# A change to a kernel

A Trainium2 kernel in raw Bass. Each change is traced through the code before it is run; then its result is given, and at the end why.

## The inputs

From the reference program:

~~~python
D_MODEL = 2048
BATCH = 1
SEQ = 256
DEPTH = 1
DA_HEADS = 4
DA_HD = 64
DA_W = DA_HEADS * 2 * DA_HD
SW_HEADS = 8
SW_KV = 2
SW_HD = 64
WINDOW = 128
SW_QW = SW_HEADS * SW_HD
SW_KW = SW_KV * SW_HD
MB_HEADS = 8
MB_HD = 64
MB_W = MB_HEADS * MB_HD
MB_BLOCK = 256
MB_TOPK = 3
MB_CHUNK = 32
Q_BLOCK = 128
N_BUCKETS = 32
MAX_DIST = 128
N_ATT_HEADS = DA_HEADS + SW_HEADS + MB_HEADS
N_BRANCH = 3
IN_W = 3 * DA_W + SW_QW + 2 * SW_KW + 3 * MB_W + N_BRANCH * D_MODEL
D_FF = 5632
CONV_W = 3
EPS = 1e-6
DEPTH_2 = 2
SB_HEADS = 8
SB_HEAD_DIM = 128
SB_WIDTH = SB_HEADS * SB_HEAD_DIM
POOL_WINDOWS = (2, 4, 8, 16)
POOL_GROUPS = len(POOL_WINDOWS)
POOL_WIDTH = D_MODEL - SB_WIDTH
POOL_GROUP_DIM = POOL_WIDTH // POOL_GROUPS
MIX_WIDTH = SB_WIDTH + POOL_WIDTH
EVEN_IN = 4 * SB_WIDTH + 2 * POOL_WIDTH
BLOCK_Q = 128
RWKV_HEAD_DIM = 64
RWKV_HEADS = D_MODEL // RWKV_HEAD_DIM
DECAY_LORA = 96
ICLR_LORA = 96
GN_EPS = 64e-5
L2_EPS = 1e-12
LN_EPS = 1e-5
N_EVEN = (DEPTH_2 + 1) // 2
def setup_inputs(seed=0):
    out = dict(first_inputs(seed))
    for name, value in second_inputs(seed + 1).items():
        if name != "x":
            out[name + "_2"] = value
    return out
def setup_inputs(seed=0):
    import zlib
    import numpy as np
    out = dict(_drawn_inputs(seed))
    spreads = {}
    factors = {'diff_subln_g': 3.129,
     'sinks': 5.254,
     'post_mix_g': 2.949,
     'pre_ffn_g': 3.091,
     'post_ffn_g': 4.315,
     'conv_b': 2.994,
     'od_w1_2': 8.0,
     'od_w2_2': 8.0,
     'od_a0_2': 7.562,
     'od_k_k_2': 23.03,
     'od_k_a_2': 4.981,
     'od_gn_w_2': 6.75,
     'od_gn_b_2': 25.304}
    for name, (base, spread) in spreads.items():
        noise = np.random.default_rng([zlib.crc32(name.encode()), seed]).standard_normal(out[name].shape)
        drawn = base * np.exp(spread * noise) if base else spread * noise
        out[name] = __import__('jax').numpy.asarray(drawn.astype(out[name].dtype))
    for name, factor in factors.items():
        out[name] = (out[name] * factor).astype(out[name].dtype)
    return out
~~~

## The kernel

This version passes the check below. Parts that the changes do not touch are left out, as marked.

~~~python
import math
from contextlib import ExitStack
import numpy as np
import concourse.bass as bass
from concourse import mybir
F32 = mybir.dt.float32
F32R = mybir.dt.float32r
ALU = mybir.AluOpType
ACT = mybir.ActivationFunctionType
AX = mybir.AxisListType
D = 2048
KT = D // 128
S = 256
D_FF = 5632
FT_TILES = D_FF // 128
PANEL = 512
EPS = 1e-6
LN_EPS = 1e-5
GN_EPS = 64e-5
NEG = -1e30
N_BUCKETS = 32
MAX_DIST = 128
N_HEADS_1 = 20
ALPHA = 4 ** 0.25
POOL_WINDOWS = (2, 4, 8, 16)
LORA = 96
def bucket_rows():
    i = np.arange(384)
    dist = 255 - i
    n = np.maximum(dist, 0)
    half = N_BUCKETS // 2
    nf = np.maximum(n, 1).astype(np.float32)
    large = half + (np.log(nf / np.float32(half)) / np.float32(math.log(MAX_DIST / half))
                    * np.float32(N_BUCKETS - half)).astype(np.int32)
    bucket = np.where(n < half, n, np.minimum(large, N_BUCKETS - 1))
    rows = np.zeros((128, 384), np.float32)
    rows[bucket, i] = 1.0
    rows[:32, dist < 0] = 0.0
    rows[32] = dist < 0
    rows[33] = dist >= 128
    return rows
def constant_tables():
    r = np.arange(128)
    eye = np.eye(128, dtype=np.float32)
    flip = eye[::-1].copy()
    marks = np.zeros((128, 20), np.float32)
    marks[32] = NEG
    marks[33, 4:12] = NEG
# ... lines 49 to 68 stand in the diff
    t["halves"] = sel
    return t
TABLE_WIDTHS = {}
def table_layout():
    at, out = 0, {}
    for name, a in constant_tables().items():
        out[name] = (at, a.shape[1])
        at += a.shape[1]
    return out, at
class Job:
    def __init__(self, name, weights, panels, chunks, stationary, looped):
        self.name, self.panels, self.chunks = name, panels, chunks
        self.weights = weights
        self.stationary = stationary
        self.looped = looped
        self.g0 = self.p0 = 0
    def place(self, g0, p0):
        self.g0, self.p0 = g0, p0
        return g0 + self.panels * self.chunks, p0 + self.panels
def build(nc, a, segments="ABCD"):
    ctx = ExitStack()
    tables, table_cols = table_layout()
    KB = 1024
    BASE = 16512
    PH = 87
    def at(name, shape, dt, kb):
        return nc.alloc_sbuf_tensor_at(name, shape, dt, offset=BASE + int(kb * KB))
    semaphores = {}
    def sem(name):
        if name not in semaphores:
            semaphores[name] = ctx.enter_context(nc.semaphore(name))
        return semaphores[name]
    def dram(name, shape):
        return nc.dram_tensor(name, shape, F32, kind="Internal").ap()
    def table(name):
        c, w = tables[name]
        return a["tables"][:, c:c + w]
    raw = [at(f"raw{i}", [128, 4, PANEL], F32, 8 * i) for i in range(4)]
    wh = [at(f"w_high{i}", [128, 4, PANEL], F32R, 32 + 8 * i) for i in range(2)]
    wl = [at(f"w_low{i}", [128, 4, PANEL], F32R, 48 + 8 * i) for i in range(2)]
    X = at("X", [128, 2, D], F32, 64)
    ident = at("ident", [128, 128], F32, 80)
    gains = at("gains", [128, 128], F32, 80.5)
    conv = at("conv", [128, 4, 88], F32, 81)
    stat = at("stat", [128, 128], F32, 82.5)
    nstat = at("nstat", [128, 96], F32, 83)
    small = at("small", [128, 128], F32, 83.5)
    vec_in = at("vec_in", [128, 128], F32, 84)
    conv_in = at("conv_in", [88, 4, 128], F32, 84.5)
    PS = [ctx.enter_context(nc.psum_tensor(f"bank{i}", [128, 512], F32)) for i in range(8)]
    jobs = []
    plan = {}
    def add_job(name, weights, panels, chunks, stationary, looped):
        j = Job(name, weights, panels, chunks, stationary, looped)
        g, p = (jobs[-1].g0 + jobs[-1].panels * jobs[-1].chunks,
                jobs[-1].p0 + jobs[-1].panels) if jobs else (0, 0)
        j.place(g, p)
        jobs.append(j)
        plan[name] = j
    def kview(w):
        return w.rearrange("(k p) n -> p k n", p=128)
    def chunk_of(g):
        for j in jobs:
            if g < j.g0 + j.panels * j.chunks:
                return j, (g - j.g0) // j.chunks, (g - j.g0) % j.chunks
        return None, 0, 0
    def width_of(g):
        j, p, _ = chunk_of(g)
        return 0 if j is None else j.weights(p)[3]
    def load_weights(sp):
        for j in jobs:
            def one(p, g, c, wait=True, slot=0):
                w, k0, col, width = j.weights(p)
                if wait:
                    sp.wait_ge(sem("w_low_made"), g - 3)
                sp.dma_start(raw[slot][:, :, 0:width],
                             w[:, k0 + 4 * c:k0 + 4 * c + 4, bass.ds(col, width)]
                             ).then_inc(sem(f"raw_loaded{slot}"), 16)
            if not j.looped:
                for p in range(j.panels):
# ... lines 149 to 154 left out
            else:
                first = 0
                if j.g0 == 0:
# ... lines 158 to 161 left out
                    first = 1
                with sp.Fori(first, j.panels // j.looped) as i:
# ... lines 164 to 289 left out
    class Turn:
        count = high = 0
        def __init__(self, tiles, split):
            self.tiles, self.split = tiles, split
            self.first, self.first_high = Turn.count, Turn.high
# ... lines 295 to 297 left out
    def turn_pe(pe, turn, src, ready):
        for n in range(turn.tiles // 2):
            m = turn.first + n
# ... lines 301 to 303 left out
            for k in range(2):
                for t in range(2):
                    tr = pe.transpose(PS[4 + m % 4][:, 256 * k + 128 * t:256 * k + 128 * t + 128],
                                      src(2 * n + k, t), ident[:, :])
            tr.then_inc(sem("turned"), 1)
    def turn_high(act, turn, out, scale=None):
        for n in range(turn.tiles // 2):
            m = turn.first + n
# ... lines 312 to 320 left out
    def turn_low(vec, turn, hi, lo, scale=None):
        for n in range(turn.tiles // 2):
            m = turn.first + n
# ... lines 324 to 337 left out
    def turned_ready(pe, turn):
        def ready(c, k):
            if c is None:
                pe.wait_ge(sem("turned_read"), turn.first + turn.tiles // 2)
            elif k % 2 == 0:
                pe.wait_ge(sem("turned_read"), turn.first + 2 * c + k // 2 + 1)
        return ready
    class Root:
        count = 0
        def __init__(self, col, width, n, eps):
            self.at = slice(col, col + width)
            self.n, self.eps = n, eps
            self.first = Root.count
# ... lines 351 to 355 left out
    def root_act(act, r):
        act.wait_ge(sem("mean_made"), r.first + 1)
        act.activation(stat[:, r.at], stat[:, r.at], ACT.Sqrt).then_inc(sem("root_made"), 1)
    def root_vec_2(vec, r):
        vec.wait_ge(sem("root_made"), r.first + 1)
        vec.reciprocal(stat[:, r.at], stat[:, r.at]).then_inc(sem("inverse_made"), 1)
        vec.wait_ge(sem("inverse_made"), r.first + 1)
    def square_sums(act, src, cols, junk, ready):
        ready()
        for t in range(2):
            op = act.activation(junk[:, t, :] if junk.shape[1] == 2 else junk[:, 0, :], src(t), ACT.Square,
# ... lines 367 to 375 left out
    def start_act(act):
        act.dma_start(X[:, :, :], XR).then_inc(sem("x_loaded"), 16)
        act.dma_start(ident[:, :], table("ident")).then_inc(sem("start_loaded"), 16)
# ... lines 379 to 458 left out
    def a_pool(gp):
        gp.dma_start(flip[:, :], table("flip")).then_inc(sem("a_loaded"), 16)
        gp.dma_start(tab[0:32, :], a["rel_bias_table"]).then_inc(sem("a_loaded"), 16)
        gp.dma_start(tab[32:34, :], table("marks")[32:34, :]).then_inc(sem("a_loaded"), 16)
        gp.dma_start(buckets[:, :], table("buckets")[0:34, :]).then_inc(sem("a_loaded"), 16)
# ... lines 464 to 470 left out
        for h in range(20):
            if h >= 4:
                gp.wait_ge(sem("scores"), last_use[h - 4] + 1)
            for q, (c, w) in enumerate(((0, 128), (128, 256))):
                src = bass.AP(tensor=bias_rows.tensor, offset=384 * h + 128 * (1 - q), ap=[[1, 128], [1, w]])
                gp.dma_start(FB[h % 4][:, c:c + w], src).then_inc(sem(f"bias_loaded{h % 4}"), 16)
# ... lines 477 to 490 left out
    def a_pe(pe):
# ... lines 492 to 502 left out
        for i in range(len(U) + 2):
            if i < len(U):
# ... lines 505 to 507 left out
                if i == 0:
                    pe.wait_ge(sem("turned_read"), TA_f.first + 11)
# ... lines 510 to 543 left out
        run_pe(pe, plan["branches"], lambda c, k: pe.wait_ge(sem("turned_read"), TA_y.first + 6) if k == 0 else None)
# ... lines 545 to 605 left out
    def a_vec(vec):
# ... lines 607 to 630 left out
        for n in range(11):
            vec.wait_ge(sem("turned"), TA_f.first + n + 1)
            q = n in (0, 1, 4, 5, 7, 8)
            m = TA_f.first + n
# ... lines 635 to 637 left out
        for i in range(len(U) + 2):
# ... lines 639 to 649 left out
            if i >= 2:
# ... lines 651 to 667 left out
                for t in range(2):
                    src, r = bank[:, 128 * t:128 * t + w], small[:, 64 + 2 * n + t:65 + 2 * n + t]
                    if kind == "a" and half == 0:
                        op = vec.tensor_scalar(TM[:, t, :], src, r, None, ALU.mult)
                    elif kind == "a":
                        op = vec.scalar_tensor_tensor(out=PJ[:, t, oc:oc + w], in0=src, scalar=r, in1=TM[:, t, :],
                                                      op0=ALU.mult, op1=ALU.add)
                    else:
                        op = vec.tensor_scalar(PJ[:, t, oc:oc + w], src, r, None, ALU.mult)
# ... lines 677 to 754 left out
    def b_pe(pe):
# ... lines 756 to 758 left out
        def turn_up(i, q, first=False):
            pe.wait_ge(sem("acc_free"), i * 2 + (j.p0 + q + 3))
            for b in range(2):
                if not first:
# ... lines 763 to 845 left out
    def b_vec(vec):
# ... lines 847 to 856 left out
        def taps(i, q, free):
            if free:
                vec.wait_ge(sem("last_tap"), i * 4 + (2 * q - 2))
            src = conv[:, :, bass.ds(i * 4 + 44 * q, 4)]
            vec.tensor_copy(CW[:, q, :, :], src).then_inc(sem("taps_ready"), 1)
            vec.wait_ge(sem("taps_ready"), i * 2 + (q + 1))
        def older_taps(i, q):
            for b in range(2):
                vec.wait_ge(sem("last_tap"), i * 4 + (2 * q + b + 1))
                for k in range(2):
                    f = 2 * b + k
                    for lag in (1, 2):
                        src = PS[4 + 2 * q + b][:, 256 * k:256 * k + 256 - lag]
                        c = CV[q][:, f, lag:256]
                        op = vec.scalar_tensor_tensor(out=c, in0=src, scalar=CW[:, q, 2 - lag, f:f + 1], in1=c,
# ... lines 872 to 926 left out
    before = at("c_before", [128, 128], F32, PH + 116)
    hidden = at("c_hidden", [128, 128], F32, PH + 116.5)
# ... lines 929 to 946 left out
    def c_pool(gp):
        c_ready(gp)
        for g in range(4):
            gp.dma_start(pools[:, g, 0:256], table(f"pool{g}a")).then_inc(sem("c_loaded"), 16)
            gp.dma_start(pools[:, g, 256:384], table(f"pool{g}b")).then_inc(sem("c_loaded"), 16)
        gp.dma_start(prow[:, :], a["ev_pool_scale_2"][0].partition_broadcast(128)).then_inc(sem("c_loaded"), 16)
        gp.dma_start(suffix[:, :], table("suffix")).then_inc(sem("c_loaded"), 16)
        gp.dma_start(m_ones[:, :], table("minus_ones")).then_inc(sem("c_loaded"), 16)
        gp.dma_start(before[:, :], table("before")).then_inc(sem("c_loaded"), 16)
        gp.dma_start(hidden[:, :], table("hidden")).then_inc(sem("c_loaded"), 16)
# ... lines 957 to 963 left out
    def c_pe(pe):
# ... lines 965 to 969 left out
        pe.wait_ge(sem("turned_read"), TC_f.first + 8)
        pe.wait_ge(sem("c_loaded"), 16 * 13)
        for i in range(8 + 2):
# ... lines 973 to 980 left out
            if 1 <= i <= 8:
# ... lines 982 to 985 left out
                pe.matmul(diagonal(bank[:, 0:384]), ident[:, :], hidden[:, :].unsqueeze(1).to_broadcast([128, 2, 128]),
# ... lines 987 to 1050 left out
    def c_vec(vec):
        turn_low(vec, TC_x, ch, cl)
        run_vec(vec, plan["even_in"])
        for n in range(8):
            m = TC_f.first + n
# ... lines 1056 to 1060 left out
        mask = before[:, :].unsqueeze(1).to_broadcast([128, 2, 128])
# ... lines 1062 to 1087 left out
            vec.tensor_tensor(m, m, PC[:, :, 5120 + 256 * g:5120 + 256 * g + 256], ALU.mult).then_inc(sem("mixed_made"), 1)
        turn_low(vec, TC_m, ch, cl)
        run_vec(vec, plan["even_out"])
        norm_vec(vec, YC, LN, "c_norm_loaded", plan["even_out"], "even_normed", 0)
    NORMS = {}
    def norm_act(act, n):
        n = n if "C" in segments else 0
        act.wait_ge(sem("variance_ready"), n + 1)
        act.activation(nstat[:, 94:96], nstat[:, 94:96], ACT.Sqrt).then_inc(sem("deviation_made"), 1)
    def norm_vec(vec, y, rows, loaded, job, done, n):
        n = n if "C" in segments else 0
        steps = [9 * n]
        def step(op):
            steps[0] += 1
            op.then_inc(sem("norm_step"), 1)
        def behind(k=0):
            vec.wait_ge(sem("norm_step"), steps[0] - k)
        vec.wait_ge(sem("acc_free"), job.p0 + job.panels + 2)
        for t in range(2):
            step(vec.scalar_tensor_tensor(out=X[:, t, :], in0=X[:, t, :], scalar=ALPHA, in1=y[:, t, :],
                                          op0=ALU.mult, op1=ALU.add))
        for t in range(2):
            behind(1) if t == 0 else behind(0)
            for c in range(4):
                op = vec.bn_stats(small[:, 24 * t + 6 * c:24 * t + 6 * c + 6], X[:, t, PANEL * c:PANEL * c + PANEL])
        step(op)
        behind()
        for t in range(2):
            op = vec.bn_aggr(small[:, 48 + 2 * t:50 + 2 * t],
                             small[:, 24 * t:24 * t + 24])
        step(op)
        behind()
        vec.tensor_scalar(nstat[:, 94:96], small[:, 49:52:2], LN_EPS, None, ALU.add).then_inc(sem("variance_ready"), 1)
        vec.wait_ge(sem("deviation_made"), n + 1)
        step(vec.reciprocal(small[:, 52:54], nstat[:, 94:96]))
        behind()
        for t in range(2):
            step(vec.tensor_scalar(X[:, t, :], X[:, t, :], small[:, 48 + 2 * t:49 + 2 * t], small[:, 52 + t:53 + t],
                                   ALU.subtract, ALU.mult))
        vec.wait_ge(sem(loaded), 32)
        for i, f in enumerate((ALU.mult, ALU.add)):
            for t in range(2):
                behind(1 if i == 0 or t == 0 else 0)
                op = vec.tensor_tensor(X[:, t, :], X[:, t, :], rows[:, i, :], f)
                if i == 0:
                    step(op)
                else:
                    op.then_inc(sem(done), 1)
    segs["B"] = (b_pe, b_act, b_vec, b_pool)
    segs["C"] = (c_pe, c_act, c_vec, c_pool)
    xT = at("d_x", [128, KT, S], F32, PH)
    xx = at("d_shift", [128, KT, S], F32, PH + 16)
    MT = at("d_mixed", [128, KT, S], F32, PH + 32)
    dh = [at(f"d_high{i}", [128, KT, S], F32R, PH + 48 + 32 * i) for i in range(2)]
    dl = [at(f"d_low{i}", [128, KT, S], F32R, PH + 64 + 32 * i) for i in range(2)]
    DS = [at(f"d_staged{i}", [128, 2, PANEL], F32, PH + 112 + 4 * i) for i in range(2)]
    LW = [at(f"d_lora_in{i}", [128, KT, LORA], F32, PH + 80 + 6 * i) for i in range(2)]
    TH = at("d_lora", [LORA, 2, S], F32, 84)
    GW = 256
    GROUPS = D // GW
    RKVG = [[at(f"d_{n}{i}", [128, 2, GW], F32, (PH, PH + 8, 0)[i] + 2 * k) for k, n in enumerate("rkvg")]
            for i in range(3)]
    ROWS = [at(f"d_rows{i}", [128, 5, GW], F32, PH + 16 + 5 * i) for i in range(2)]
    GN_ROWS = [at(f"d_norm_rows_of{i}", [128, 2, GW], F32, (PH + 26, PH + 28, 8)[i]) for i in range(3)]
    ROW_NAMES = ("od_w0_2", "od_a0_2", "od_k_k_2", "od_k_a_2", "od_r_k_2", "od_gn_w_2", "od_gn_b_2")
    W0, A0, KK, KA, RK, GNW, GNB = range(7)
    W2 = [at(f"d_lora_out{i}", [LORA, 2, GW], F32, PH + 30 + 2 * i) for i in range(2)]
    KH = [at(f"d_key{i}", [128, 2, GW], F32, PH + 34 + 2 * i) for i in range(2)]
    NEG_B = [at(f"d_minus_b{i}", [128, 2, GW], F32, PH + 38 + 2 * i) for i in range(2)]
    FR = [at(f"d_feature_rows{i}", [128, 4, 512], F32, PH + 42 + 8 * i) for i in range(2)]
    MBK = [at(f"d_products{i}", [128, 2, 2, 4, 256], F32, (PH + 58, 16)[i]) for i in range(2)]
    MB, MK = [[[MBK[i][:, kind, t, :, :] for t in range(2)] for i in range(2)] for kind in range(2)]
    tk, tw, ta, tq, tr, te, tn, tb = [at(f"d_t{i}", [128, 2, GW], F32, PH + 74 + 2 * i) for i in range(8)]
    XI = [at(f"d_inverse{t}", [128, 4, 128], F32, PH + 90 + 2 * t) for t in range(2)]
    XT = [[at(f"d_inverse_turned{i}{t}", [128, 4, 128], F32, (PH + 94, 10)[i] + 2 * t) for t in range(2)]
          for i in range(2)]
    YI = [at(f"d_step{t}", [128, 4, 128], F32, PH + 98 + 2 * t) for t in range(2)]
    DR = [at(f"d_right{t}", [128, 4, 64], F32, PH + 102 + t) for t in range(2)]
    SA = [at(f"d_removed{t}", [128, 4, 64], F32, PH + 104 + t) for t in range(2)]
    OO = at("d_o", [128, 2, GW], F32, PH + 106)
# ... lines 1168 to 1178 stand in the diff
    ol = at("d_o_low", [128, KT, S], F32R, PH + 58)
    YD = at("d_out", [128, 2, D], F32, PH)
    LD = at("d_norm_rows", [128, 2, D], F32, PH + 16)
    x_kept2 = dram("x_kept2", [S, D])
    XKEPT2 = x_kept2.rearrange("(t p) d -> p t d", p=128)
    kept = dram("rkvg", [4, S, D])
    C = math.exp(-0.5)
    if "D" in segments:
        for n, (name, w) in enumerate((("r", "od_w_r_2"), ("k", "od_w_k_2"), ("v", "od_w_v_2"), ("g", "od_w_g_2"))):
            wv = kview(a[w][0])
            add_job("odd_" + name, (lambda wv: lambda p: (wv, 0, PANEL * p, PANEL))(wv), 4, 4,
                    (lambda n: lambda p, c: (dh[n % 2], dl[n % 2], 4 * c))(n), 0)
        w_oo = kview(a["od_w_o_2"][0])
        add_job("odd_out", lambda p: (w_oo, 0, PANEL * p, PANEL), 4, 4, lambda p, c: (oh, ol, 4 * c), 0)
        TD_x, TD_o = Turn(16, False), Turn(16, True)
    STEPS = {
        "prep_pe": ["lora", "sums", "turn0", "turn1", "turn2", "turn3"],
        "prep_act": ["sigmoids", "squares", "root", "growth", "state_decay", "before", "turned0", "turned1", "turned2",
                     "turned3"],
        "prep_pool": ["kk", "u", "r", "k", "rk", "rkr"],
        "prep_vec": ["lora_w", "lora_a", "norm_sum", "norm_floor", "norm_inverse", "kk", "a1", "k_new", "cs_before",
                     "b", "a", "bonus_sum"],
        "score_pe": [str(j) for j in range(8)],
        "score_vec": [str(j) for j in range(8)],
        "level_pe": ["0Y0", "0Y1"] + [f"{k}{s}{t}" for k in range(1, 7) for s in "YZ" for t in range(2)],
        "level_vec": [f"0{s}{t}" for t in range(2) for s in "YX"] + [
            x for k in range(1, 7) for x in (f"{k}Y0", f"{k}Y1", *([f"{k}X0"] if k < 6 else []), f"{k}T0",
                                             *([f"{k}X1"] if k < 6 else []), f"{k}T1")],
        "level_pool": ["m0", "T0", "m1", "T1"],
        "state_pe": ["d0", "s0", "u", "o0", "d1", "s1", "o1"],
        "state_act": ["d0", "s0", "d1", "s1", "o"],
        "state_vec": ["u0", "u1"],
        "post_act": ["silu", "squares", "root"],
        "post_vec": ["sum", "mean", "centre", "var", "eps", "inverse", "norm"],
        "post_pool": ["bonus", "gain", "bias", "with_bonus", "out"],
    }
    def mark(section, step, n):
        return n * len(STEPS[section]) + (STEPS[section].index(step) + 1)
    def await_step(eng, section, step, n):
        eng.wait_ge(sem(section), mark(section, step, n))
    def by_head(x):
        return x[:, :, :].rearrange("p t (h e) -> p (t h) e", e=64)
    def wide(col, n=64):
        return col.unsqueeze(2).to_broadcast([128, 8, n])
    def row(n, i):
        r = ROWS[n % 2][:, i, :] if i < GNW else GN_ROWS[n % 3][:, i - GNW, :]
        return r.unsqueeze(1).to_broadcast([128, 2, GW])
    def group_loads(sp):
        for par in range(2):
            sp.wait_ge(sem(f"rkvg_stored{par}"), 16 * 8)
        sp.wait_ge(sem("w_low_made"), plan["odd_out"].g0 + 2)
        for n in range(GROUPS):
            if n >= 3:
                await_step(sp, "post_pool", "out", n - 3)
            for k in range(4):
                sp.dma_start(RKVG[n % 3][k][:, :, :],
                             kept[k].rearrange("(t p) d -> p t d", p=128)[:, :, GW * n:GW * n + GW]
                             ).then_inc(sem(f"group_loaded{n % 3}"), 16)
            if n >= 2:
                await_step(sp, "prep_vec", "bonus_sum", n - 2)
            for k, name in enumerate(ROW_NAMES):
                src = a[name][0].rearrange("h e -> (h e)") if name == "od_r_k_2" else a[name][0]
                sp.dma_start(ROWS[n % 2][:, k, :] if k < GNW else GN_ROWS[n % 3][:, k - GNW, :], src[GW * n:GW * n + GW].partition_broadcast(128)
                             ).then_inc(sem(f"group_loaded{n % 3}"), 16)
            if n >= 2:
                await_step(sp, "prep_pe", "lora", n - 2)
            for k, name in enumerate(("od_w2_2", "od_a2_2")):
                sp.dma_start(W2[n % 2][:, k, :], a[name][0][:, GW * n:GW * n + GW]
                             ).then_inc(sem(f"group_loaded{n % 3}"), 16)
    def loaded(eng, n):
        eng.wait_ge(sem(f"group_loaded{n % 3}"), 16 * 13 * (n // 3 + 1))
    def prep_pe(pe, n, part):
        par = n % 2
        if part == 1:
            loaded(pe, n)
            if n >= 1:
                await_step(pe, "score_vec", "7", n - 1)
            for i in range(2):
                for t in range(2):
                    mm = pe.matmul(PS[6 + i][:, GW * t:GW * t + GW], TH[:, i, 128 * t:128 * t + 128], W2[n % 2][:, i, :],
                                   start=True, stop=True)
            mm.then_inc(sem("prep_pe"), 1)
        if part == 2:
            await_step(pe, "prep_act", "sigmoids", n)
            for t in range(2):
                pe.matmul(PS[6][:, GW * t:GW * t + GW], centred[:, :], tw[:, t, :], start=True, stop=True)
            for p in range(2):
                pe.matmul(PS[7][:, p:p + 1], tw[:, 0, 128 * p:128 * p + 128], halves[:, 0:1], start=True, stop=False)
                mm = pe.matmul(PS[7][:, p:p + 1], tw[:, 1, 128 * p:128 * p + 128], halves[:, 1:2], start=False, stop=True)
            mm.then_inc(sem("prep_pe"), 1)
        if part in (5, 6):
# ... lines 1270 to 1273 left out
            for j in (0, 1) if part == 5 else (2, 3):
# ... lines 1275 to 1277 left out
                for q, src in enumerate((tq, tr, NEG_B[par], KH[par])):
                    tr_ = pe.transpose(PS[6 + j % 2][:, 128 * q:128 * q + 128], src[:, t, 128 * p:128 * p + 128],
# ... lines 1280 to 1327 left out
    def prep_vec(vec, n, part):
# ... lines 1329 to 1332 left out
        if part == 1:
            await_step(vec, "prep_pe", "lora", n)
            for i, dst in enumerate((tw, ta)):
                inc(vec.tensor_tensor(dst[:, :, :], PS[6 + i][:, :].rearrange("p (t n) -> p t n", t=2), row(n, W0 + i),
# ... lines 1337 to 1358 left out
        if part == 4:
            await_step(vec, "prep_act", "before", n)
# ... lines 1361 to 1377 left out
    def score_vec(vec, n, parts=range(8)):
        for j in parts:
            t, p, h = score_parts()[j]
            await_step(vec, "score_pe", str(j), n)
            vec.tensor_tensor(MBK[n % 2][:, :, t, 2 * p + h, :], PS[6 + h][:, :].rearrange("p (m s) -> p m s", m=2),
                              both[:, :].unsqueeze(1).to_broadcast([128, 2, 256]), ALU.mult
# ... lines 1384 to 1388 left out
    def level_pe(pe, n, k, stage):
        inc = lambda op: op.then_inc(sem("level_pe"), 1)
        for t in range(2):
# ... lines 1392 to 1401 left out
            else:
                await_step(pe, "level_vec", f"{k}Y{t}", n)
                if k == 1:
                    await_step(pe, "level_pool", f"T{t}", n)
                else:
                    await_step(pe, "level_vec", f"{k - 1}T{t}", n)
# ... lines 1408 to 1414 left out
    def level_vec(vec, n, k, stage):
        inc = lambda op: op.then_inc(sem("level_vec"), 1)
        for t in range(2):
            x = XT[n % 2][t]
            if k == 0:
                await_step(vec, "level_pe", f"0Y{t}", n)
                inc(vec.tensor_tensor(YI[t][:, :, :], four(2 * t), bcast4(lev[:, 0, :]), ALU.mult))
                await_step(vec, "level_vec", f"0Y{t}", n)
                inc(vec.tensor_tensor(XI[t][:, :, :], YI[t][:, :, :], bcast4(ident[:, :]), ALU.add))
            elif stage == "Y":
                await_step(vec, "level_pe", f"{k}Y{t}", n)
                inc(vec.tensor_tensor(YI[t][:, :, :], four(2 * t), bcast4(lev[:, k, :]), ALU.mult))
# ... lines 1427 to 1431 left out
    def level_pool(gp, n):
        inc = lambda op: op.then_inc(sem("level_pool"), 1)
        for t in range(2):
            x = XT[n % 2][t]
            await_step(gp, "score_vec", str(4 * t + 3), n)
            inc(gp.tensor_tensor(x[:, :, :], MB[n % 2][t][:, :, 0:128], bcast4(lev0t[:, :]), ALU.mult))
# ... lines 1438 to 1512 left out
    def state_vec(vec, n, part):
# ... lines 1514 to 1517 left out
        for h in range(2):
            q = slice(64 * h, 64 * h + 64)
            f = DSM[q, n % 3, 8:10].unsqueeze(2).to_broadcast([64, 2, 64])
            src = PS[4][q, 0:256].rearrange("p (k e) -> p k e", k=2)[:, :, 64 * h:64 * h + 64]
            vec.tensor_tensor(U0[q, :, 64 * h:64 * h + 64], src, f, ALU.mult).then_inc(sem("state_vec"), 1)
# ... lines 1523 to 1526 left out
    def pipeline(eng, level, state, prep, post, score):
# ... lines 1528 to 1530 left out
        for n in range(GROUPS + 1):
            if n < GROUPS:
                level(eng, n, 0, "Y")
            for half in range(1, 13):
                if n < GROUPS:
                    level(eng, n, (half + 1) // 2, "ZY"[half % 2])
                if n >= 1 and half in STATE_AT:
                    state(eng, n - 1, STATE_AT[half])
                if n + 1 < GROUPS and half in PREP_AT:
                    prep(eng, n + 1, PREP_AT[half])
                if n >= 1 and half in POST_AT:
                    post(eng, n - 1, POST_AT[half])
                if n + 1 < GROUPS and half in SCORE_AT:
                    score(eng, n + 1, SCORE_AT[half])
    def idle(*args):
        pass
    def post_act(act, n, part):
        par = n % 2
        if part == 1:
            act.activation(RKVG[n % 3][3][:, :, :], RKVG[n % 3][3][:, :, :], ACT.Silu).then_inc(sem("post_act"), 1)
        if part == 2:
            await_step(act, "post_vec", "centre", n)
            act.activation(P1[:, :, :], OO[:, :, :], ACT.Square).then_inc(sem("post_act"), 1)
        if part == 3:
            await_step(act, "post_vec", "eps", n)
            act.activation(DSM[:, n % 3, 32:40], DSM[:, n % 3, 32:40], ACT.Sqrt).then_inc(sem("post_act"), 1)
    def post_vec(vec, n, part):
        par = n % 2
        inc = lambda op: op.then_inc(sem("post_vec"), 1)
        m, w = DSM[:, n % 3, 24:32], DSM[:, n % 3, 32:40]
        if part == 1:
            await_step(vec, "state_act", "o", n)
            inc(vec.tensor_reduce(m, by_head(OO), AX.X, ALU.add))
            await_step(vec, "post_vec", "sum", n)
            inc(vec.tensor_scalar(m, m, 1.0 / 64, None, ALU.mult))
            await_step(vec, "post_vec", "mean", n)
            inc(vec.tensor_tensor(by_head(OO), by_head(OO), wide(m), ALU.subtract))
        if part == 2:
            await_step(vec, "post_act", "squares", n)
            inc(vec.tensor_reduce(w, by_head(P1), AX.X, ALU.add))
            await_step(vec, "post_vec", "var", n)
            inc(vec.tensor_scalar(w, w, 1.0 / 64, GN_EPS, ALU.mult, ALU.add))
        if part == 3:
            await_step(vec, "post_act", "root", n)
            inc(vec.reciprocal(w, w))
            await_step(vec, "post_vec", "inverse", n)
            inc(vec.tensor_tensor(by_head(OO), by_head(OO), wide(w), ALU.mult))
    def post_pool(gp, n, part):
        par = n % 2
        inc = lambda op: op.then_inc(sem("post_pool"), 1)
        if part == 1:
            inc(gp.tensor_tensor(by_head(P2), by_head(RKVG[n % 3][2]), wide(DSM[:, n % 3, 16:24]), ALU.mult))
        if part == 4:
            await_step(gp, "post_vec", "norm", n)
            inc(gp.tensor_tensor(OO[:, :, :], OO[:, :, :], row(n, GNW), ALU.mult))
            await_step(gp, "post_pool", "gain", n)
            inc(gp.tensor_tensor(OO[:, :, :], OO[:, :, :], row(n, GNB), ALU.add))
            await_step(gp, "post_pool", "bias", n)
            inc(gp.tensor_tensor(OO[:, :, :], OO[:, :, :], P2[:, :, :], ALU.add))
            await_step(gp, "post_pool", "with_bonus", n)
            await_step(gp, "post_act", "silu", n)
            inc(gp.tensor_tensor(OT[:, :, GW * n:GW * n + GW], OO[:, :, :], RKVG[n % 3][3][:, :, :], ALU.mult))
    def d_ready(e):
        if "C" in segments:
            e.wait_ge(sem("even_normed"), 2)
        else:
            e.wait_ge(sem("x_loaded"), 16)
    MU = {"r": 0, "w": 1, "k": 2, "v": 3, "a": 4, "g": 5}
    ORDER = "rwakvg"
    GEMMS = "rkvg"
    def d_pool(gp):
        d_ready(gp)
        gp.dma_start(XKEPT2, X[:, :, :]).then_inc(sem("x_kept2"), 16)
        for i, name in enumerate(("od_w1_2", "od_a1_2")):
            gp.dma_start(LW[i][:, :, :], a[name][0].rearrange("(k p) n -> p k n", p=128)).then_inc(sem("lora_loaded"), 16)
        n = 0
        for k, name in enumerate(GEMMS):
            j = plan["odd_" + name]
            for p in range(4):
                gp.wait_ge(sem("acc_free"), j.p0 + p + 3)
                gp.dma_start(kept[k].rearrange("(t p) d -> p t d", p=128)[:, :, PANEL * p:PANEL * p + PANEL],
                             DS[p % 2][:, :, :]).then_inc(sem(f"rkvg_stored{p % 2}"), 16)
# ... lines 1613 to 1624 stand in the diff
        gp.dma_start(X[:, :, :], XKEPT2).then_inc(sem("x_back2"), 16)
        for i, nm in enumerate(("ln_g_2", "ln_b_2")):
            gp.dma_start(LD[:, i, :], a[nm][1].partition_broadcast(128)).then_inc(sem("d_norm_loaded"), 16)
    def d_pe(pe):
        turn_pe(pe, TD_x, lambda k, t: X[:, t, 128 * k:128 * k + 128], lambda n: d_ready(pe))
        def lora(i):
            pe.wait_ge(sem("lora_loaded"), 32)
            pe.wait_ge(sem("mixed"), 4 * (2 + i))
            for k in range(KT):
                mm = pe.matmul(PS[4 + i][0:LORA, 0:S], LW[i][:, k, :], MT[:, k, :], start=(k == 0), stop=(k == KT - 1))
            mm.then_inc(sem("lora_products"), 1)
        for n, name in enumerate(GEMMS):
# ... lines 1637 to 1643 stand in the diff
                lambda n: await_step(pe, "post_pool", "out", n))
        run_pe(pe, plan["odd_out"], turned_ready(pe, TD_o))
    def d_act(act):
        def high(n, i):
            k = slice(4 * i, 4 * i + 4)
            act.wait_ge(sem("mixed"), 4 * (0, 3, 4, 5)[n] + i + 1)
            act.activation(dh[n % 2][:, k, :], MT[:, k, :], ACT.Copy).then_inc(sem("mix_high_made"), 1)
        for n in range(8):
            m = TD_x.first + n
            act.wait_ge(sem("turned"), m + 1)
            act.activation(xT[:, 2 * n:2 * n + 2, :], PS[4 + m % 4][:, :].rearrange("p (k s) -> p k s", k=2), ACT.Copy
                           ).then_inc(sem("turned_read"), 1)
            if n % 2 == 1 and n >= 3:
                high(0, n // 2 - 1)
        high(0, 3)
        stores = [0]
        def free(p):
            if stores[0] >= 2:
                act.wait_ge(sem(f"rkvg_stored{p % 2}"), 16 * (stores[0] // 2))
            stores[0] += 1
        def lora(i):
            act.wait_ge(sem("lora_products"), i + 1)
            act.activation(TH[:, i, :], PS[4 + i][0:LORA, 0:S], ACT.Tanh if i == 0 else ACT.Copy
                           ).then_inc(sem("lora_hidden"), 1)
        for n, name in enumerate(GEMMS):
            def post(p, n=n):
                if n == 0 and p in (1, 2):
                    lora(p - 1)
            def each(c, n=n):
                first = 12 if n == 0 else 5
                if n < 3 and first <= c < first + 4:
                    high(n + 1, c - first)
            run_act(act, plan["odd_" + name], lambda p, t: DS[p % 2][:, t, :], free, post, each)
        pipeline(act, idle, state_act, prep_act, post_act, idle)
        turn_high(act, TD_o, oh)
        run_act(act, plan["odd_out"], lambda p, t: YD[:, t, PANEL * p:PANEL * p + PANEL])
        norm_act(act, 1)
    def d_vec(vec):
        def shift(i):
            k = slice(4 * i, 4 * i + 4)
            vec.wait_ge(sem("turned_read"), TD_x.first + 2 * i + 2)
            vec.tensor_tensor(xx[:, k, 1:S], xT[:, k, 0:S - 1], xT[:, k, 1:S], ALU.subtract)
            vec.tensor_scalar(xx[:, k, 0:1], xT[:, k, 0:1], -1.0, None, ALU.mult).then_inc(sem("shift_made"), 1)
        def mixed(name, i):
            if name in "ak":
                vec.wait_ge(sem("lora_products"), "ak".index(name) + 1)
            for k in range(4 * i, 4 * i + 4):
                c = 32 + 16 * MU[name] + k
                op = vec.scalar_tensor_tensor(out=MT[:, k, :], in0=xx[:, k, :], scalar=gains[:, c:c + 1],
                                              in1=xT[:, k, :], op0=ALU.mult, op1=ALU.add)
            op.then_inc(sem("mixed"), 1)
        def low(n, i):
            k = slice(4 * i, 4 * i + 4)
            vec.wait_ge(sem("mix_high_made"), 4 * n + i + 1)
            vec.tensor_tensor(dl[n % 2][:, k, :], MT[:, k, :], dh[n % 2][:, k, :].bitcast(F32), ALU.subtract
                              ).then_inc(sem("mix_low_made"), 1)
        shift(0)
        for i in range(4):
            if i < 3:
                shift(i + 1)
            vec.wait_ge(sem("shift_made"), i + 1)
            mixed("r", i)
            if i:
                low(0, i - 1)
        low(0, 3)
        for n, name in enumerate(GEMMS):
            def each(c, n=n):
                if n == 0:
                    if c < 12:
                        mixed("wak"[c // 4], c % 4)
                    else:
                        low(1, c - 12)
                elif n < 3 and c < 4:
                    mixed(GEMMS[n + 1], c)
                elif n < 3 and 5 <= c < 9:
                    low(n + 1, c - 5)
            run_vec(vec, plan["odd_" + name], None, each)
        pipeline(vec, level_vec, state_vec, prep_vec, post_vec, score_vec)
        turn_low(vec, TD_o, oh, ol)
        run_vec(vec, plan["odd_out"])
# ... lines 1724 to 1762 left out
def make(inputs, segments="ABCD"):
# ... lines 1764 to 1766 left out
    for name in INPUTS:
        v = np.ascontiguousarray(inputs[name])
        arrays[f"in_{name}"] = v
        args[name] = nc.dram_tensor(f"in_{name}", v.shape, mybir.dt.from_np(v.dtype), kind="ExternalInput").ap()
    tables = np.concatenate([v for v in constant_tables().values()], axis=1)
    arrays["in_tables"] = np.ascontiguousarray(tables)
    args["tables"] = nc.dram_tensor("in_tables", tables.shape, F32, kind="ExternalInput").ap()
    args["out"] = nc.dram_tensor("out_0", (1, S, D), F32, kind="ExternalOutput").ap()
# ... lines 1775 to 1781 left out
~~~

## The check

Each version is built for the chip and then run in the instruction-level simulator with its race detector on. The run must end, and the outputs must be finite and agree with the reference within bounds. A version can fail by a data race, a semaphore race, a deadlock, NaN or inf, wrong values, a read of memory that it has not written, or a refusal by the build. The simulator fills memory that was never written with NaN and refuses most reads of bytes that still belong to an earlier tile.

## Change 1, to the kernel above

~~~diff
--- before.py
+++ after.py
@@ -49,20 +49,20 @@
     t = {"ident": eye, "flip": flip, "buckets": bucket_rows(), "marks": marks}
     t["suffix"] = -(r[:, None] >= r[None, :]).astype(np.float32)
     t["minus_ones"] = -np.ones((128, 128), np.float32)
-    t["before"] = (r[:, None] < r[None, :]).astype(np.float32)
-    t["hidden"] = (NEG * (r[:, None] >= r[None, :])).astype(np.float32)
-    t["upto"] = (r[:, None] <= r[None, :]).astype(np.float32)
-    t["centred"] = t["upto"] - (r[:, None] < 64).astype(np.float32)
-    for k in range(7):
-        a, b = r[:, None] >> k, r[None, :] >> k
-        t[f"level{k}"] = ((a == b + 1) & (b % 2 == 0)).astype(np.float32)
-    t["level0t"] = t["level0"].T.copy()
     for g, w in enumerate(POOL_WINDOWS):
         tp, tq = np.arange(256)[:, None], np.arange(256)[None, :]
         m = ((tp <= tq) & (tp > tq - w)) / np.minimum(tq + 1, w).astype(np.float32)
         m = (m - (tp == tq)).astype(np.float32)
         t[f"pool{g}a"] = m[:128]
         t[f"pool{g}b"] = m[128:, 128:]
+    for k in range(7):
+        a, b = r[:, None] >> k, r[None, :] >> k
+        t[f"level{k}"] = ((a == b + 1) & (b % 2 == 0)).astype(np.float32)
+    t["level0t"] = t["level0"].T.copy()
+    t["before"] = (r[:, None] < r[None, :]).astype(np.float32)
+    t["hidden"] = (NEG * (r[:, None] >= r[None, :])).astype(np.float32)
+    t["upto"] = (r[:, None] <= r[None, :]).astype(np.float32)
+    t["centred"] = t["upto"] - (r[:, None] < 64).astype(np.float32)
     sel = np.zeros((128, 2), np.float32)
     sel[64:, 0] = 1.0
     sel[:64, 1] = 1.0
@@ -1168,11 +1168,13 @@
     P1 = at("d_p1", [128, 2, GW], F32, PH + 108)
     P2 = at("d_p2", [128, 2, GW], F32, PH + 110)
     U0 = at("d_state", [128, 2, 128], F32, 86)
-    lev = at("d_levels", [128, 7, 128], F32, PH + 112.5)
-    lev0t = at("d_level0t", [128, 128], F32, PH + 116)
-    both = at("d_causal", [128, 256], F32, PH + 116.5)
-    centred = at("d_centred", [128, 128], F32, PH + 117.5)
-    halves = at("d_halves", [128, 2], F32, PH + 118)
+    D_TABLES = 11 * 128 + 2
+    d_tables = at("d_tables", [128, D_TABLES], F32, PH + 112.5)
+    lev = d_tables[:, 0:7 * 128].rearrange("p (k s) -> p k s", k=7)
+    lev0t = d_tables[:, 7 * 128:8 * 128]
+    both = d_tables[:, 8 * 128:10 * 128]
+    centred = d_tables[:, 10 * 128:11 * 128]
+    halves = d_tables[:, 11 * 128:D_TABLES]
     DSM = at("d_small", [128, 3, 64], F32, PH + 118.5)
     OT = at("d_gated", [128, 2, D], F32, 64)
     oh = at("d_o_high", [128, KT, S], F32R, PH + 42)
@@ -1613,12 +1615,9 @@
         for par in range(2):
             gp.wait_ge(sem(f"rkvg_stored{par}"), 16 * 8)
         gp.memset(U0[:, :, :], 0.0).then_inc(sem("state_cleared"), 1)
-        for src, dst in ((f"level{k}", lev[:, k, :]) for k in range(7)):
-            gp.dma_start(dst, table(src)).then_inc(sem("d_loaded"), 16)
-        for src, dst in (("level0t", lev0t[:, :]), ("before", both[:, 0:128]), ("upto", both[:, 128:256]),
-                         ("centred", centred[:, :]), ("halves", halves[:, :])):
-            gp.dma_start(dst, table(src)).then_inc(sem("d_loaded"), 16)
-        gp.wait_ge(sem("d_loaded"), 16 * 12)
+        first = tables["level0"][0]
+        gp.dma_start(d_tables[:, :], a["tables"][:, first:first + D_TABLES]).then_inc(sem("d_loaded"), 16)
+        gp.wait_ge(sem("d_loaded"), 16)
         pipeline(gp, lambda e, n, k, stage: level_pool(e, n) if k == 0 else None, idle, prep_pool, post_pool, idle)
         gp.wait_ge(sem("turned"), TD_o.first + 8)
         gp.wait_ge(sem("x_kept2"), 16)
@@ -1637,7 +1636,7 @@
             run_pe(pe, plan["odd_" + name], (lambda n: lambda c, k: pe.wait_ge(sem("mix_low_made"), 4 * n + c + 1)
                                              if k == 0 else None)(n),
                    (lambda p: lora(p) if p < 2 else None) if n == 0 else None)
-        pe.wait_ge(sem("d_loaded"), 16 * 12)
+        pe.wait_ge(sem("d_loaded"), 16)
         pipeline(pe, level_pe, state_pe, prep_pe, idle, score_pe)
         await_step(pe, "state_act", "o", GROUPS - 1)
         turn_pe(pe, TD_o, lambda k, t: OT[:, t, 128 * k:128 * k + 128],
~~~

### Trace

1. The diff, hunk by hunk.
 - Hunk 1 reorders `constant_tables()`: the pool tables move up, then `level0`..`level6`, `level0t`, `before`, `hidden`, `upto`, `centred`, and `halves` last.
 - Hunk 2 replaces five SBUF tensors by one, `d_tables` of [128, 1410] F32 at PH + 112.5, with views `lev`, `lev0t`, `both`, `centred`, `halves`.
 - Hunk 3 replaces twelve DMAs by one DMA of columns `first:first + D_TABLES`; the wait on `d_loaded` falls from 192 to 16.
 - Hunk 4 does the same to the PE's wait on `d_loaded`.

2. Does the reorder break readers that go by name? `table_layout()` walks `constant_tables().items()`, and `make` concatenates `.values()` of the same dict, so offset and data follow the same insertion order. `table("before")`, `table("hidden")` and `table("pool{g}a")` in `c_pool` look up the new offsets. The loop variables `a, b` are local to the function. Named lookups stay right.

3. Space. 11 * 128 + 2 = 1410 floats is 5640 bytes. From PH + 112.5 KiB (115200 bytes past PH) the end is 120840; `DSM` starts at 118.5 * 1024 = 121344. There is no overlap. The view offsets in bytes are 0 for `lev`, 3584 for `lev0t` (PH + 116), 4096 for `both` (PH + 116.5), 5120 for `centred` (PH + 117.5) and 5632 for `halves` (PH + 118). These are exactly the old addresses.

4. Is the single DMA's shape legal? The source is `a["tables"][:, first:first + 1410]` with `first = tables["level0"][0]`. From `level0` to the end the table holds 7 + 1 + 1 + 1 + 1 + 1 = 12 blocks of 128 columns and 2 more, 1538 columns. The slice ends inside the array, and both sides are [128, 1410] F32. It is in bounds, and it leaves the last 128 columns of the table unread. That leftover raises the question of which columns land where.

5. Run the columns by hand, relative to `first`:
 - 0..895: `level0`..`level6`, into `lev`. Right.
 - 896..1023: `level0t`, into `lev0t`. Right.
 - 1024..1151: `before`, into `both[:, 0:128]`. Right.
 - 1152..1279: the next key inserted is `hidden`, since the added lines read `t["before"]`, `t["hidden"]`, `t["upto"]`, `t["centred"]`. It lands in `both[:, 128:256]`. The removed code put `upto` there: `("upto", both[:, 128:256])`.
 - 1280..1407: `upto` lands in `centred`.
 - 1408..1409: the first two columns of `centred` land in `halves`.
 Three of the five views therefore hold wrong data. No printed line moves `hidden` elsewhere; all of the table function between the context lines and `t["halves"] = sel` is visible.

6. Is the semaphore side sound? One DMA adds 16, and both printed waits ask for 16. The Trainium skill states, in its DMA page, that only the full 16 means all data landed, so the full count covers the whole transfer. The Pool issues it after both `rkvg_stored` waits, as before, so the staging buffers at PH + 112..120 are drained. The first Vector use of `lev` follows `level_pe` `0Y0`, which the PE produces after its own wait; `both` in `score_vec` follows `score_pe`. Some prologue lines of `pipeline` are left out and are not needed here.

7. What do the wrong values do? `score_vec` computes `MBK[...] = PS[6 + h] * both`, with `both` broadcast over the two kinds. For columns 0..127 the mask is still `before`. For columns 128..255 the mask is now `NEG * (r >= c)`, which is -1e30 on and below the diagonal and 0 above it. Any ordinary score there, say 0.1, becomes -1e29; the intended values are 1 for r <= c.

8. `centred` feeds `pe.matmul(PS[6][...], centred[:, :], tw[:, t, :])` in `prep_pe` part 2. With `upto` the cumulative sum counts from row 0 instead of from the middle, so its range doubles on one side. With the constant `C = exp(-0.5)` as the decay bound, which its unprinted use suggests, the exponent can approach 0.6065 * 128, about 78. That makes growth factors larger but does not by itself pass the fp32 limit. `halves` should be 0/1 columns; it now holds 0 and -1 (rows 1..63 of column 0, rows 2..63 of column 1), so the decay sums in `PS[7]` have the wrong sign and terms.

9. Does the -1e30 reach an output as finite garbage, or does it overflow? The consumer lines of `MB`/`MK` columns 128..255 in `state_pe` are left out. Of the printed readers, `level_pool` takes only `MB[...][:, :, 0:128]`; the second half belongs to the causal `upto` part, which includes the diagonal and hence fits the output products `o0`, `o1`. `OO` then follows through `state_act` `o`.
 With `OO` near 1e29 or 1e30, `act.activation(P1[:, :, :], OO[:, :, :], ACT.Square)` needs about 1e58..1e60, beyond the fp32 limit of 3.4e38. ScalarE computes in fp32, as the Trainium skill says of that engine, so `P1` holds inf. Then `tensor_reduce` gives inf, Sqrt stays inf, and the reciprocal is 0. For the square to remain finite, `OO` would have to stay below 1.8e19, that is, the scores times values below about 1e-11 throughout.

10. Could the overflow come still earlier? Anti-causal scores (r > c), previously zeroed, carry a growth ratio that can itself be many orders of magnitude; times 1e30 such an entry may pass 3.4e38 already in `MBK`. Later sums could then mix infinities into NaN. Either path ends non-finite, even where a multiply by 0 might hide a finite part.

11. Weighing. Build legality, bounds, slot space and the `d_loaded` counts hold. The certain fault on every schedule is the `hidden` table inside the contiguous block, which shifts `both`'s second half, `centred` and `halves`. It is wrong from the first group of segment D. Because the intruding values are -1e30 and the group norm squares the result, the forecast is inf or NaN along the way, ahead of a plain finite mismatch.

Verdict before the run: it produces NaN or inf (chance of passing: 2 in 100).

### Result

The version produced NaN or inf.

~~~text
NonfiniteError: d_products0_172 has 3198 nonfinite elements, 19.51904296875%
~~~

## Trying a fix

Step 5 found it; step 10 names the early overflow. In `d_products0_172`, 3198 at 19.51904296875% means 16384 elements, one 128 by 128 block of `MBK[0]`. The repair must take `hidden` out of the run from `level0` to `halves`, which also realigns `centred` and `halves`.

~~~diff
--- before.py
+++ after.py
@@ -50,4 +50,5 @@
     t["suffix"] = -(r[:, None] >= r[None, :]).astype(np.float32)
     t["minus_ones"] = -np.ones((128, 128), np.float32)
+    t["hidden"] = (NEG * (r[:, None] >= r[None, :])).astype(np.float32)
     for g, w in enumerate(POOL_WINDOWS):
         tp, tq = np.arange(256)[:, None], np.arange(256)[None, :]
@@ -61,5 +62,4 @@
     t["level0t"] = t["level0"].T.copy()
     t["before"] = (r[:, None] < r[None, :]).astype(np.float32)
-    t["hidden"] = (NEG * (r[:, None] >= r[None, :])).astype(np.float32)
     t["upto"] = (r[:, None] <= r[None, :]).astype(np.float32)
     t["centred"] = t["upto"] - (r[:, None] < 64).astype(np.float32)
~~~

From `level0` the table now holds 7 + 1 + 1 + 1 + 1 blocks of 128 columns and 2 more: 1410, exactly `D_TABLES`, in the order of the views. `c_pool` still finds `hidden` by name. The single DMA and both waits for 16 stay. The remaining risk is a left-out wait on `d_loaded` or a left-out use of the five views that the NaN or inf stopped the run from reaching; it is small. Chance of passing: 94 in 100.

The patched version passed the check.

The run confirms that, with `hidden` ahead of `level0`, the single DMA fills all five views rightly; the patched version was not run on a chip. The patch cures the fault and gives up nothing: one DMA and the waits for 16 remain. `hidden` could equally stand just before the `level` loop. The message fixes 16384 elements; that they form one 128 by 128 block is inferred, since it prints no shape.

## Why change 1 failed

The DMA copies one run of columns, `a["tables"][:, first:first + D_TABLES]`, so the insertion order in `constant_tables()` must equal the view order in `d_tables`, with nothing in between. The rule comes from the code. Before the change each table had its own copy through `table(src)`, which looks up the offset by name, so the order did not matter. A chip would load the same wrong tables and go wrong too.

The trace in hindsight. Step 5 decided it, by counting the columns one by one. Step 9 looked for the overflow in `ACT.Square` and rested on left-out `state_pe` lines; step 11 kept that as its ground. The message reports it earlier, in the products buffer, the place step 10 had offered. It does not separate the share of the wrong mask from that of the wrong `centred`. Step 8's decay bound is a guess from the unprinted use of `C`. What the group norm would have made of the values was not run.

To carry over. When several loads by name become one load of a contiguous column range, list the producer's insertion order with running column offsets and compare it with every destination view, including tables in between that no view wants.
